# A change to a kernel

A Trainium2 kernel in Tile. Each change is traced through the code before it is run; then its result is given, and at the end why.

## The inputs

From the reference program:

~~~python
D_MODEL = 1024
BATCH = 1
SEQ = 1024
DEPTH = 1
GDN_HEAD_K = 128
GDN_HEAD_V = 128
GDN_HEADS = D_MODEL // GDN_HEAD_V
GDN_CONV = 4
GDN_CHUNK = 64
GDN_QK_DIM = GDN_HEADS * GDN_HEAD_K
GDN_V_DIM = GDN_HEADS * GDN_HEAD_V
GDN_CONV_DIM = 2 * GDN_QK_DIM + GDN_V_DIM
ATT_HEAD_DIM = 128
ATT_HEADS = D_MODEL // ATT_HEAD_DIM
ATT_KV_HEADS = 2
ATT_Q_DIM = ATT_HEADS * ATT_HEAD_DIM
ATT_KV_DIM = ATT_KV_HEADS * ATT_HEAD_DIM
IDX_HEADS = 8
IDX_DIM = 64
TOPK_MAX = 256
Q_BLOCK = 128
ROPE_THETA = 500000.0
ROPE_FRACTION = 4
D_FF = 4 * D_MODEL
EPS = 1e-6
IN_SPLITS = (GDN_CONV_DIM, GDN_V_DIM, GDN_HEADS, GDN_HEADS,
             ATT_Q_DIM, ATT_KV_DIM, ATT_KV_DIM,
             IDX_HEADS * IDX_DIM, IDX_DIM, IDX_HEADS,
             D_MODEL, D_MODEL)
IN_PROJ_DIM = (GDN_CONV_DIM + GDN_V_DIM + 2 * GDN_HEADS + ATT_Q_DIM + 2 * ATT_KV_DIM
               + IDX_HEADS * IDX_DIM + IDX_DIM + IDX_HEADS + 2 * D_MODEL)
kernel_name = "hybrid_gdn_dsa_gated_merge"
def setup_inputs(seed: int = 0) -> dict:
    key = jax.random.key(seed)
    ks = jax.random.split(key, 14)
    f32 = jnp.float32
    def gain(k, n):
        return 1.0 + 0.02 * jax.random.normal(k, (DEPTH, n), f32)
    x = jax.random.normal(ks[0], (BATCH, SEQ, D_MODEL), f32)
    norm_mix_g = gain(ks[1], D_MODEL)
    w_in = jax.random.normal(ks[2], (DEPTH, D_MODEL, IN_PROJ_DIM), f32) * D_MODEL ** -0.5
    conv_w = jax.random.normal(ks[3], (DEPTH, GDN_CONV, GDN_CONV_DIM), f32) * GDN_CONV ** -0.5
    a_log = jnp.log(jax.random.uniform(ks[4], (DEPTH, GDN_HEADS), f32, 1.0, 16.0))
    dt = jnp.exp(jax.random.uniform(ks[5], (DEPTH, GDN_HEADS), f32, math.log(1e-3), math.log(1e-1)))
    dt_bias = dt + jnp.log(-jnp.expm1(-dt))
    gdn_norm_g = gain(ks[6], GDN_HEAD_V)
    q_norm_g = gain(ks[7], ATT_HEAD_DIM)
    k_norm_g = gain(ks[8], ATT_HEAD_DIM)
    w_out = jax.random.normal(ks[9], (DEPTH, D_MODEL, D_MODEL), f32) * D_MODEL ** -0.5
    norm_mlp_g = gain(ks[10], D_MODEL)
    w_mlp_up = jax.random.normal(ks[11], (DEPTH, D_MODEL, D_FF), f32) * D_MODEL ** -0.5
    w_mlp_down = jax.random.normal(ks[12], (DEPTH, D_FF, D_MODEL), f32) * D_FF ** -0.5
    return {"x": x, "norm_mix_g": norm_mix_g, "w_in": w_in, "conv_w": conv_w,
            "a_log": a_log, "dt_bias": dt_bias, "gdn_norm_g": gdn_norm_g,
            "q_norm_g": q_norm_g, "k_norm_g": k_norm_g, "w_out": w_out,
            "norm_mlp_g": norm_mlp_g, "w_mlp_up": w_mlp_up, "w_mlp_down": w_mlp_down}
def setup_inputs(seed=0):
    import zlib
    import numpy as np
    out = dict(_drawn_inputs(seed))
    spreads = {}
    factors = {'norm_mix_g': 3.883,
     'gdn_norm_g': 8.0,
     'q_norm_g': 8.0,
     'k_norm_g': 8.0,
     'norm_mlp_g': 11.997}
    for name, (base, spread) in spreads.items():
        noise = np.random.default_rng([zlib.crc32(name.encode()), seed]).standard_normal(out[name].shape)
        drawn = base * np.exp(spread * noise) if base else spread * noise
        out[name] = __import__('jax').numpy.asarray(drawn.astype(out[name].dtype))
    for name, factor in factors.items():
        out[name] = (out[name] * factor).astype(out[name].dtype)
    return out
~~~

## The kernel

This version passes the check below. Parts that the changes do not touch are left out, as marked.

~~~python
import math
from contextlib import ExitStack
import numpy as np
import concourse.bass as bass
import concourse.tile as tile
from concourse import mybir
F32 = mybir.dt.float32
F32R = mybir.dt.float32r
BF16 = mybir.dt.bfloat16
F16 = mybir.dt.float16
I32 = mybir.dt.int32
AF = mybir.ActivationFunctionType
OP = mybir.AluOpType
AX = mybir.AxisListType
PSUM = bass.MemoryType.PSUM
DRAM = bass.MemoryType.DRAM
P = 128
S = 1024
D = 1024
NB = S // P
KT = D // P
HALF = 512
H = 8
FF = 4096
EPS = 1e-6
TOPK = 256
NEG = -1.0e30
LOW = -1.0e38
# ... lines 29 to 32 left out
C_GA = 4096
C_GB = 4104
# ... lines 35 to 37 left out
C_IQ = 5648
C_IK = 6160
C_IW = 6224
C_GATEA = 6232
C_GATEB = 7256
def body(tc, a, out, dbg=None):
    nc = tc.nc
    ctx = ExitStack()
    V, A, G, PE, SY = nc.vector, nc.scalar, nc.gpsimd, nc.tensor, nc.sync
    def pool(name, bufs=1, side=None, space=None):
        kw = {}
# ... lines 49 to 52 left out
        if space is not DRAM:
            kw["reuse_waits"] = "tile"
        es = ExitStack()
# ... lines 56 to 60 left out
    w_in = a["w_in"][0]
# ... lines 62 to 71 left out
    ident = cst.tile([P, P], F32, name="ident")
# ... lines 73 to 81 left out
    ht_hi = [[htp.tile([P, HALF], F32R, name=f"hh{k}_{h}") for h in range(2)] for k in range(KT)]
    ht_lo = [[htp.tile([P, HALF], F32R, name=f"hl{k}_{h}") for h in range(2)] for k in range(KT)]
    def rsq(pl, dst, src, n, tag):
        t = pl.tile([P, n], F32, name=tag + "t")
        V.tensor_scalar(dst.bitcast(I32), src.bitcast(I32), -0.5, float(0x5F3759DF), op0=OP.mult, op1=OP.add)
        for _ in range(3):
            V.scalar_tensor_tensor(t, dst, -0.5, src, op0=OP.mult, op1=OP.mult)
            V.tensor_tensor(t, t, dst, op=OP.mult)
            V.scalar_tensor_tensor(dst, t, 1.5, dst, op0=OP.add, op1=OP.mult)
    def split(hi, lo, src, eng=V):
        A.activation(hi, src, AF.Copy)
        eng.tensor_tensor(lo, src, hi.bitcast(F32), op=OP.subtract)
    def wunit(wp, pieces, width, zero=False, rb=2, eng=V):
        raw = wp.tile([P, KT, width], F32, name="wraw", bufs=rb)
        if zero:
            G.memset(raw, 0.0)
        for dst, src, n in pieces:
            SY.dma_start(raw[:, :, dst:dst + n], w_in[:, src:src + n].rearrange("(k p) c -> p k c", p=P))
        hi = wp.tile([P, KT, width], F32R, name="whi")
        lo = wp.tile([P, KT, width], F32R, name="wlo")
        split(hi, lo, raw, eng)
        return hi, lo
    def mm_c(ps, wh, wl, c0, half):
        n = 0
        for k in range(KT):
            h_, l_ = wh[:, k, c0:c0 + P], wl[:, k, c0:c0 + P]
            for l, r in ((h_, ht_hi[k][half]), (h_, ht_lo[k][half]), (l_, ht_hi[k][half])):
                PE.matmul(ps, l, r, start=n == 0, stop=n == 3 * KT - 1)
                n += 1
    def mm_t(ps, wh, wl, tb):
        half, o = tb // 4, (tb % 4) * P
        n = 0
        for k in range(KT):
            h_, l_ = ht_hi[k][half][:, o:o + P], ht_lo[k][half][:, o:o + P]
# ... lines 116 to 118 left out
    def norm_stats(pl, xs, n):
        ss = pl.tile([P, n], F32, name="nss")
        for i, xt in enumerate(xs):
            junk = pl.tile([P, D], F32, name="njunk")
# ... lines 123 to 128 left out
    def norm_transpose(pl, pp, xs, r, gcol, hi, lo, tag):
        ys = []
# ... lines 131 to 142 left out
    wp, wp_es = pool("wp1", bufs=2, side="right")
    n1, n1_es = pool("n1", side="right")
    pd, pd_es = pool("pd", bufs=3, space=PSUM)
# ... lines 146 to 154 left out
    g025 = cst.tile([P, 1], F32, name="g025")
    V.tensor_scalar(g025, vecs[:, 112:113], 0.25, None, op0=OP.mult)
    for half in range(2):
# ... lines 158 to 184 left out
    wh, wl = wunit(wp, [(0, C_GA, 8), (8, C_GB, 8), (16, C_IW, 8), (64, C_IK, 64)], P, zero=True, rb=1, eng=G)
    misc = ix.tile([P, S], F32, name="misc")
    for half in range(2):
        ps = pd.tile([P, HALF], F32, name="dd")
# ... lines 189 to 191 left out
    for half in range(2):
        ps = p1.tile([P, 4, P], F32, name="tp")
# ... lines 194 to 196 left out
    def rope(pl, v, tab, nb, b0, heads, hd, tag, eng=V):
# ... lines 198 to 214 left out
    for nm, src in (("ikh", khh), ("ikl", kll)):
        t = ix.tile([P, S], F32R, name=nm)
        for half in range(2):
# ... lines 218 to 232 left out
    A.activation(gt, gt, AF.Exp, scale=-1.0)
    V.tensor_scalar(gu, gt, 1.0, None, op0=OP.add)
    A.activation(gl_, gu, AF.Ln)
    V.tensor_scalar(gd, gu, -1.0, None, op0=OP.add)
    V.tensor_tensor(gt, gt, gd, op=OP.subtract)
    V.reciprocal(gu, gu)
    V.tensor_tensor(gt, gt, gu, op=OP.mult)
    V.tensor_tensor(gl_, gl_, gt, op=OP.add)
    V.scalar_tensor_tensor(gl_, gx, 0.0, gl_, op0=OP.max, op1=OP.add)
    V.scalar_tensor_tensor(gl_, gl_, -1.0, aexp[:, None, :].to_broadcast([P, NB, H]), op0=OP.mult, op1=OP.mult)
    beta = col("beta")
    A.activation(beta, mt[:, :, 8:16], AF.Exp, scale=-1.0)
    V.tensor_scalar(beta, beta, 1.0, None, op0=OP.add)
# ... lines 246 to 249 left out
    gc, ngc, eg, egl, egd = (col(n) for n in ("gc", "ngc", "eg", "egl", "egd"))
# ... lines 251 to 259 left out
    for u in range(2):
        wh, wl = wunit(wp, [(0, C_IQ + u * 256, 256)], 256, rb=1, eng=G)
        q = ix.tile([P, 6, 4, 64], F32, name="iq")
        for t2 in range(3):
            ps = pd.tile([P, 2, 256], F32, name="dd")
# ... lines 265 to 268 left out
        for qb in range(2, NB):
            n = (qb + 1) * P
            if qb % 2 == 0:
                qs = ix.tile([P, 2, 4, P], F32R, name="iqs", bufs=1)
# ... lines 273 to 278 left out
            qt = ix.tile([P, 4, P], F32R, name="iqt", bufs=2)
# ... lines 280 to 294 left out
            if u == 1:
                G.affine_select(scores[qb][:, n - P:], scores[qb][:, n - P:], pattern=[[-1, P]],
                                compare_op=OP.is_ge, fill=LOW, base=0, channel_multiplier=1)
                dump(f"score{qb}", scores[qb])
    def proj_t(c0):
        wh, wl = wunit(wp, [(0, c0, 256)], 256, rb=1, eng=G)
        t = ix.tile([P, NB, 256], F32, name="pj", bufs=2)
        for t2 in range(4):
            ps = pd.tile([P, 2, 256], F32, name="dd")
# ... lines 304 to 307 left out
    def norm_rope(t, gain):
        v = t.rearrange("p b (h d) -> p b h d", h=2)
        ss = ix.tile([P, NB, 2], F32, name="hss", bufs=2)
        for b in range(NB):
            for hh in range(2):
                junk = ix.tile([P, P], BF16, name="hj")
# ... lines 314 to 338 left out
    def topk():
# ... lines 340 to 343 left out
        chains = [(slice(0, 4), None), (slice(4, 5), 6), (slice(5, 6), 7)]
        V.memset(cand, 0.0)
        for bit in range(31, -1, -1):
            for cs, act in chains:
# ... lines 348 to 350 left out
                if act is None:
                    for qb in range(2, 6):
                        junk = scp.tile([P, S], F16, name="tkeq")
                        V.tensor_scalar(junk[:, :(qb + 1) * P], scores[qb], cand[:, qb - 2:qb - 1], None,
                                        op0=OP.is_ge, op1=OP.add, accum_out=cnt[:, qb - 2:qb - 1])
                    lim, cmp = float(TOPK), OP.is_ge
                else:
                    n = (act + 1) * P
                    junk = scp.tile([P, S], F16, name="tkcm")
                    A.activation(junk[:, :n], scores[act], AF.Sign, scale=-1.0, bias=cand[:, cs],
                                 accum_out=cnt[:, cs])
                    lim, cmp = float(n - 2 * TOPK), OP.is_le
                if bit == 31:
                    V.tensor_scalar(thr[:, cs].bitcast(I32), cnt[:, cs], lim, -1.0, op0=cmp, op1=OP.add)
                else:
                    V.tensor_scalar(tmp[:, cs], cnt[:, cs], lim, float(1 << bit), op0=cmp, op1=OP.mult)
                    V.tensor_tensor(thr[:, cs].bitcast(I32), thr[:, cs].bitcast(I32), tmp[:, cs],
                                    op=OP.bitwise_xor)
            yield
        nxt = scp.tile([P, 2, 2], F32, name="nxt")
        for qb in (6, 7):
            n = (qb + 1) * P
            c = qb - 2
            junk = scp.tile([P, S], F16, name="tkeq")
            V.tensor_scalar(junk[:, :n], scores[qb], thr[:, c:c + 1], None,
                            op0=OP.is_gt, op1=OP.add, accum_out=cnt[:, c:c + 1])
            yield
            for p_, c0 in enumerate((0, HALF)):
                c1 = min(n, c0 + HALF)
                big = scp.tile([P, HALF], F32, name="tkcm")
                V.tensor_scalar(big[:, :c1 - c0], scores[qb][:, c0:c1], thr[:, c:c + 1], BIG,
                                op0=OP.is_le, op1=OP.mult)
                V.tensor_tensor_reduce(out=big[:, :c1 - c0], in0=scores[qb][:, c0:c1], in1=big[:, :c1 - c0],
                                       op0=OP.add, op1=OP.min, scale=1.0, scalar=BIG,
                                       accum_out=nxt[:, p_, c - 4:c - 3])
            yield
        V.tensor_tensor(nxt[:, 0], nxt[:, 0], nxt[:, 1], op=OP.min)
        nxt = nxt[:, 0]
        tm, ti, ni = tmp[:, 4:6], thr[:, 4:6].bitcast(I32), nxt.bitcast(I32)
        V.tensor_scalar(tm, cnt[:, 4:6], float(TOPK), -1.0, op0=OP.is_ge, op1=OP.mult)
        V.tensor_tensor(ni, ni, ti, op=OP.bitwise_xor)
        V.tensor_tensor(ni, ni, tm, op=OP.bitwise_and)
        V.tensor_tensor(ti, ti, ni, op=OP.bitwise_xor)
        need = scp.tile([P, 6], F32, name="need")
        for qb in range(2, NB):
            V.tensor_scalar(junk[:, :(qb + 1) * P], scores[qb], thr[:, qb - 2:qb - 1], None,
                            op0=OP.is_gt, op1=OP.add, accum_out=cnt[:, qb - 2:qb - 1])
        V.tensor_scalar(need, cnt, -1.0, float(TOPK), op0=OP.mult, op1=OP.add)
        for qb in range(2, NB):
            n = (qb + 1) * P
            th = thr[:, qb - 2:qb - 1]
            eq = scp.tile([P, S], F16, name="tkeq")
            cum = scp.tile([P, S], F16, name="tkcm")
            V.tensor_scalar(eq[:, :n], scores[qb], th, None, op0=OP.is_equal)
            V.tensor_tensor_scan(cum[:, :n], eq[:, :n], eq[:, :n], 0.0, op0=OP.add, op1=OP.max)
            V.scalar_tensor_tensor(cum[:, :n], cum[:, :n], need[:, qb - 2:qb - 1], eq[:, :n],
                                   op0=OP.is_le, op1=OP.mult)
            V.scalar_tensor_tensor(eq[:, :n], scores[qb], th, cum[:, :n], op0=OP.is_gt, op1=OP.add)
            V.tensor_scalar(masks[qb], eq[:, :n], -1.0, -NEG, op0=OP.add, op1=OP.mult)
            dump(f"mask{qb}", masks[qb])
            yield
    for qb in range(2):
        if qb:
            G.memset(masks[qb][:, :P], 0.0)
        G.tensor_copy(masks[qb][:, qb * P:], cmask)
    tk = topk()
    def tk_step(n):
        for _ in range(n):
            next(tk, None)
    p1_es.close()
    pd_es.close()
    OG = dr.tile([H, P, S], F32, name="OG")
    ZA = [dr.tile([NB, 4, 32, 32], F32, name=f"ZA{h}") for h in range(H)]
    ZU = [dr.tile([NB * 4, 8, 4, 32], F32, name=f"ZU{h}") for h in range(H)]
    wp, wp_es = pool("wp2", bufs=2, side="right")
    gp, gp_es = pool("gp", side="right")
    pd, pd_es = pool("pd2", bufs=2, space=PSUM)
    pt, pt_es = pool("pt2", bufs=2, space=PSUM)
# ... lines 429 to 650 stand in the diff
        es.close()
    OA = dr.tile([H, P, S], F32, name="OA")
    M1 = dr.tile([H, P, S], F32, name="M1")
    SG = dr.tile([H, P, S], F32, name="SG")
    ka, ka_es = pool("ka", side="right")
    ap, ap_es = pool("ap4", side="right")
    pS, pS_es = pool("pS4", bufs=2, space=PSUM)
    pT, pT_es = pool("pT4", bufs=2, space=PSUM)
    pO, pO_es = pool("pO4", bufs=1, space=PSUM)
    kTh = [ka.tile([P, S], F32R, name=f"kTh{g}") for g in range(2)]
    kTl = [ka.tile([P, S], F32R, name=f"kTl{g}") for g in range(2)]
    vh = ka.tile([P, NB, 256], F32R, name="vh")
    vl = ka.tile([P, NB, 256], F32R, name="vl")
    for half in range(2):
        bs = slice(half * 4, half * 4 + 4)
        t = ap.tile([P, 4, 256], F32, name="gog", bufs=1)
        SY.dma_start(t, KD.rearrange("(b p) c -> p b c", p=P)[:, bs, :])
        for g in range(2):
            ps = pT.tile([P, 4, P], F32, name="pt")
            for i in range(4):
                PE.transpose(ps[:, i, :], t[:, i, g * P:(g + 1) * P], ident)
            hs = slice(half * HALF, (half + 1) * HALF)
            split(kTh[g][:, hs], kTl[g][:, hs], ps.rearrange("p a b -> p (a b)"))
# ... lines 674 to 676 left out
    def attend(qb, g):
        n = (qb + 1) * P
        ql = ap.tile([P, 4, P], F32, name="ql", bufs=2)
        SY.dma_start(ql, QD[qb * P:(qb + 1) * P, g * HALF:(g + 1) * HALF].rearrange("p (h d) -> p h d", h=4))
        ps = pT.tile([P, 4, P], F32, name="pt")
        for i in range(4):
            PE.transpose(ps[:, i, :], ql[:, i, :], ident)
# ... lines 684 to 687 left out
        for i in range(4):
            pi = ap.tile([P, S], F32, name="pr", bufs=5)
            mx = ap.tile([P, 2], F32, name="mx", bufs=4)
            for c, c0 in enumerate(range(0, n, HALF)):
                c1 = min(n, c0 + HALF)
                s_ = pS.tile([P, HALF], F32, name="s")[:, :c1 - c0]
# ... lines 694 to 696 left out
                V.tensor_tensor_reduce(out=pi[:, c0:c1], in0=s_, in1=masks[qb][:, c0:c1], op0=OP.add, op1=OP.max,
                                       scale=P ** -0.5, scalar=LOW, accum_out=mx[:, c:c + 1])
            nm = ap.tile([P, 2], F32, name="nm", bufs=4)
            V.tensor_scalar(nm[:, 0:1], mx[:, 0:1], mx[:, 1:2] if n > HALF else mx[:, 0:1], -1.0,
                            op0=OP.max, op1=OP.mult)
            A.activation(pi[:, :n], pi[:, :n], AF.Exp, bias=nm[:, 0:1], accum_out=nm[:, 1:2])
            V.reciprocal(mx[:, 0:1], nm[:, 1:2])
            V.tensor_scalar(pi[:, :n], pi[:, :n], mx[:, 0:1], None, op0=OP.mult)
            pr.append(pi)
        o_ = pO.tile([P, 4, P], F32, name="o")
        of = o_.rearrange("p a b -> p (a b)")
        for kb in range(qb + 1):
            ps = pT.tile([P, 4, P], F32, name="pt")
            for i in range(4):
                PE.transpose(ps[:, i, :], pr[i][:, kb * P:(kb + 1) * P], ident)
            ph = ap.tile([P, HALF], F32R, name="ph", bufs=2)
            pl = ap.tile([P, HALF], F32R, name="pl", bufs=2)
# ... lines 714 to 719 left out
        A.activation(oa, o_, AF.Copy)
        SY.dma_start(OA[4 * g:4 * g + 4, :, qb * P:(qb + 1) * P].rearrange("h p c -> p h c"), oa)
    def gates(h):
        def tiles(c0):
            wh, wl = wunit(wp, [(0, c0 + h * P, P)], P)
            for half in range(2):
                ps = pd.tile([P, HALF], F32, name="dd")
# ... lines 727 to 731 left out
        og = ap.tile([P, S], F32, name="gog", bufs=1)
        SY.dma_start(og, OG[h])
        for half, hs, ps, th in tiles(C_GZ):
            V.scalar_tensor_tensor(zz[:, hs], th, 1.0, ps, op0=OP.add, op1=OP.mult)
            V.tensor_tensor(zz[:, hs], zz[:, hs], og[:, hs], op=OP.mult)
        for half, hs, ps, th in tiles(C_GATEA):
            V.scalar_tensor_tensor(zz[:, hs], th, 1.0, zz[:, hs], op0=OP.add, op1=OP.mult)
        SY.dma_start(M1[h], zz)
        for half, hs, ps, th in tiles(C_GATEB):
# ... lines 741 to 751 left out
    for es in (pO_es, pT_es, pS_es, pd_es, ap_es, ka_es, wp_es, mk_es, ht_es):
        es.close()
    xp, xp_es = pool("xp", side="left")
# ... lines 755 to 758 left out
    pd, pd_es = pool("pd5", bufs=4, space=PSUM)
    woh, wol = [], []
    for k in range(KT):
        raw = wo.tile([P, D], F32, name="wor", bufs=2)
        SY.dma_start(raw, w_out[k * P:(k + 1) * P, :])
        woh.append(wo.tile([P, D], F32R, name=f"woh{k}"))
        wol.append(wo.tile([P, D], F32R, name=f"wol{k}"))
# ... lines 766 to 768 left out
    def merge_out(tb):
        ts = slice(tb * P, (tb + 1) * P)
        SY.dma_start(x1[tb], x[ts, :])
        tiles = []
        for nm, src in (("mo", OA), ("ms", SG), ("mm", M1)):
# ... lines 774 to 777 left out
        V.tensor_tensor(o_, o_, s_, op=OP.mult)
        V.tensor_tensor(o_, o_, m_, op=OP.add)
# ... lines 780 to 782 left out
        for c in range(2):
            cs = slice(c * HALF, (c + 1) * HALF)
            ps = pd.tile([P, HALF], F32, name="dd")
# ... lines 786 to 790 left out
            V.tensor_tensor(x1[tb][:, cs], x1[tb][:, cs], ps, op=OP.add)
    def norm2(half, tmp, pp):
        for k in range(KT):
            h2h[k, half] = h2p[half].tile([P, HALF], F32R, name=f"h2h{k}_{half}")
            h2l[k, half] = h2p[half].tile([P, HALF], F32R, name=f"h2l{k}_{half}")
        xs = x1[half * 4:half * 4 + 4]
        r = norm_stats(tmp, xs, 4)
        norm_transpose(tmp, pp, xs, r, 104, [h2h[k, half] for k in range(KT)],
                       [h2l[k, half] for k in range(KT)], "tp")
# ... lines 800 to 817 left out
    for fc in range(FF // (FC * P)):
        hid = {}
        for f in range(FC):
            f0 = (fc * FC + f) * P
            raw = mp.tile([P, KT, P], F32, name="ur", bufs=2)
            SY.dma_start(raw, w_up[:, f0:f0 + P].rearrange("(k p) c -> p k c", p=P))
            uh = mp.tile([P, KT, P], F32R, name="uh", bufs=2)
            ul = mp.tile([P, KT, P], F32R, name="ul", bufs=2)
            split(uh, ul, raw)
            for half in range(2):
                ps = pu.tile([P, HALF], F32, name="up")
                n = 0
                for k in range(KT):
                    for l, r in ((uh, h2h), (uh, h2l), (ul, h2h)):
                        PE.matmul(ps, l[:, k, :], r[k, half], start=n == 0, stop=n == 3 * KT - 1)
                        n += 1
                rl = mp.tile([P, HALF], F32, name="rl", bufs=2)
                A.activation(rl, ps, AF.Relu)
                A.activation(rl, rl, AF.Square)
                hh_ = mp.tile([P, HALF], F32R, name="hidh", bufs=10)
                hl_ = mp.tile([P, HALF], F32R, name="hidl", bufs=10)
                split(hh_, hl_, rl)
                hid[f, half] = (hh_, hl_)
        for c in range(2):
            cs = slice(c * HALF, (c + 1) * HALF)
            dw = []
            for f in range(FC):
                f0 = (fc * FC + f) * P
                raw = mp.tile([P, HALF], F32, name="dr", bufs=3)
                SY.dma_start(raw, w_down[f0:f0 + P, cs])
                dh = mp.tile([P, HALF], F32R, name="dh", bufs=6)
                dl = mp.tile([P, HALF], F32R, name="dl", bufs=6)
                split(dh, dl, raw)
                dw.append((dh, dl))
            for tb in range(NB):
                half, o0 = tb // 4, (tb % 4) * P
                ps = pw.tile([P, HALF], F32, name="dn")
                n = 0
                for f in range(FC):
                    hh_, hl_ = (t[:, o0:o0 + P] for t in hid[f, half])
                    dh, dl = dw[f]
                    for l, r in ((hh_, dh), (hh_, dl), (hl_, dh)):
                        PE.matmul(ps, l, r, start=n == 0, stop=n == 3 * FC - 1)
                        n += 1
                V.tensor_tensor(x1[tb][:, cs], x1[tb][:, cs], ps, op=OP.add)
                if fc == FF // (FC * P) - 1:
# ... lines 864 to 869 stand in the diff
    i = np.arange(P)
    c["c_triu"] = (i[:, None] <= i[None, :]).astype(np.float32)
    c["c_mask"] = np.where(i[None, :] <= i[:, None], 0.0, NEG).astype(np.float32)
    fa = [float.fromhex(s) for s in (
        "0x1.0p+0", "0x1.c2ef76p-2", "0x1.8d275ep-3", "0x1.5dc95ap-4", "0x1.341190p-5", "0x1.0f5386p-6",
        "0x1.ddee9cp-8", "0x1.a4ee40p-9", "0x1.72ba44p-10", "0x1.46831ap-11", "0x1.1f91f0p-12",
        "0x1.fa8b84p-14", "0x1.be2188p-15", "0x1.88ec22p-16", "0x1.5a0f4ep-17", "0x1.30c94ep-18")]
    def table(f):
        ang = np.arange(S, dtype=np.float32)[:, None] * np.array(f, np.float32)[None, :]
        cs, sn = np.cos(ang), np.sin(ang)
        t = np.stack([np.concatenate([cs, cs], 1), np.concatenate([-sn, sn], 1)]).astype(np.float32)
        return np.ascontiguousarray(t.reshape(2, NB, P, -1).transpose(2, 0, 1, 3))
    c["c_ropea"] = table(fa)
    c["c_ropei"] = table(fa[::2])
# ... lines 884 to 887 left out
    c["c_xinit"] = xi.reshape(P, 8, 32)
    return c
_INS = ["x", "norm_mix_g", "w_in", "conv_w", "a_log", "dt_bias", "gdn_norm_g", "q_norm_g", "k_norm_g",
        "w_out", "norm_mlp_g", "w_mlp_up", "w_mlp_down"]
def kernel(**inputs):
    import concourse.bacc as bacc
    from concourse.bass_utils import run_bass_kernel_spmd
# ... lines 895 to 897 left out
    host.update(constants())
    for n, v in host.items():
        v = np.ascontiguousarray(v)
        arrays[f"in_{n}_dram"] = v
        aps[n] = nc.dram_tensor(f"in_{n}_dram", v.shape, mybir.dt.from_np(v.dtype), kind="ExternalInput").ap()
    o = nc.dram_tensor("out_0_dram", (1, S, D), F32, kind="ExternalOutput").ap()
# ... lines 904 to 907 left out
~~~

## The check

Each version is built for the chip and then run in the instruction-level simulator with its race detector on. The run must end, and the outputs must be finite and agree with the reference within bounds. A version can fail by a data race, a semaphore race, a deadlock, NaN or inf, wrong values, a read of memory that it has not written, or a refusal by the build. The simulator fills memory that was never written with NaN and refuses most reads of bytes that still belong to an earlier tile. Tile gives a tile its slot at its first write; tiles of one tag take their slots in the order in which the code first writes them, while other ready work may be reordered; a deadlock over slots is found when the kernel is built. The race detector takes semaphore waits and drains, with what follows from them, as order. Queue order serves between TensorE's matmuls and transposes, except in the row-tile case below; on another engine it does not order a compute instruction's write after an earlier compute instruction's read, whatever the distance. It also counts as data races, when nothing orders them, two engines on one PSUM bank and 32-partition quadrant, reads included; two matmuls from different row tiles of one tiling mode into one bank and quadrant; and two Pool instructions in which different Q7 cores both read or both write the same 16 partitions, the cores being counted from each operand's start partition. A wait on an engine's compute instruction covers its earlier compute instructions. Most reads of SBUF or PSUM bytes last written under another tensor's name are refused, padding included.

## Change 1, to the kernel above

~~~diff
--- before.py
+++ after.py
@@ -429,222 +429,377 @@
     pc, pc_es = pool("pc2", bufs=2, space=PSUM)
     po, po_es = pool("po2", bufs=1, space=PSUM)
     pj_, pj_es = pool("pj2", bufs=1, space=PSUM)
+    wv = Weave(tc)
+    V_, A_, G_, PE_, SY_ = (wv.engine(e, n) for e, n in ((V, "V"), (A, "A"), (G, "G"), (PE, "PE"), (SY, "SY")))
     blk = lambda t, b: t[:, b * P:(b + 1) * P]
-    def conv_silu2(ct, name, bufs):
-        wh, wl = wunit(wp, [(0, ct * P, P)], P)
-        u = gp.tile([P, 3 + S], F32, name="cu", bufs=2)
-        G.memset(u[:, 0:3], 0.0)
+    st = [dict() for _ in range(H)]
+    units = [(h, c) for h in range(H) for c in "kqv"]
+    ctile = {"q": 0, "k": 8, "v": 16}
+    raws, whl, cus = {}, {}, {}
+    def load(u):
+        h, c = units[u]
+        ct = ctile[c] + h
+        raws[u] = wp.tile([P, KT, P], F32, name="wraw")
+        SY_.dma_start(raws[u], w_in[:, ct * P:(ct + 1) * P].rearrange("(k p) c -> p k c", p=P))
+    def weights():
+        for u in range(2):
+            load(u)
+        for u in range(len(units)):
+            yield
+            if u > 1:
+                yield ("dense", u - 2)
+            yield "A"
+            hi = wp.tile([P, KT, P], F32R, name="whi")
+            lo = wp.tile([P, KT, P], F32R, name="wlo")
+            A_.activation(hi, raws[u], AF.Copy)
+            yield
+            yield "V"
+            V_.tensor_tensor(lo, raws[u], hi.bitcast(F32), op=OP.subtract)
+            whl[u] = hi, lo
+            yield
+            wv.done("w", u)
+            if u + 2 < len(units):
+                load(u + 2)
+    def dense():
+        for u in range(len(units)):
+            yield ("w", u)
+            if u > 1:
+                yield ("conv", u - 2)
+            hi, lo = whl[u]
+            cu = gp.tile([P, 3 + S], F32, name="cu", bufs=2)
+            cus[u] = cu
+            G_.memset(cu[:, 0:3], 0.0)
+            wv.add(3, conv(u))
+            for half in range(2):
+                ps = pd.tile([P, HALF], F32, name="dd")
+                n = 0
+                for k in range(KT):
+                    h_, l_ = hi[:, k, :], lo[:, k, :]
+                    for l, r in ((h_, ht_hi[k][half]), (h_, ht_lo[k][half]), (l_, ht_hi[k][half])):
+                        PE_.matmul(ps, l, r, start=n == 0, stop=n == 3 * KT - 1)
+                        n += 1
+                        yield 0.0
+                cus[u, half] = ps
+                wv.done("half", (u, half))
+            wv.done("dense", u)
+    def conv(u):
+        h, c = units[u]
+        ct = ctile[c] + h
+        cu = cus[u]
         for half in range(2):
-            ps = pd.tile([P, HALF], F32, name="dd")
-            mm_c(ps, wh, wl, 0, half)
-            A.activation(u[:, 3 + half * HALF:3 + (half + 1) * HALF], ps, AF.Copy)
+            yield ("half", (u, half))
+            yield 0.2
+            A_.activation(cu[:, 3 + half * HALF:3 + (half + 1) * HALF], cus[u, half], AF.Copy)
         cw = [vecs[:, j * 24 + ct:j * 24 + ct + 1] for j in range(4)]
-        o = gp.tile([P, S], F32, name=name, bufs=bufs)
-        A.activation(o, u[:, 0:S], AF.Copy, scale=cw[0])
+        if c == "k" and h > 2:
+            yield ("out", h - 3)
+        if c == "q" and h > 1:
+            yield ("scan", h - 2)
+        if c == "v" and h:
+            yield ("values", h - 1)
+        yield
+        o = gp.tile([P, S], F32, name={"k": "kt", "q": "qt", "v": "t4"}[c], bufs={"k": 3, "q": 2, "v": 1}[c])
+        A_.activation(o, cu[:, 0:S], AF.Copy, scale=cw[0])
         for j in range(1, 4):
-            V.scalar_tensor_tensor(o, u[:, j:j + S], cw[j], o, op0=OP.mult, op1=OP.add)
-        A.activation(u[:, 0:S], o, AF.Tanh, scale=0.5)
-        V.scalar_tensor_tensor(o, u[:, 0:S], 1.0, o, op0=OP.add, op1=OP.mult)
-        return o
+            yield
+            yield "V"
+            V_.scalar_tensor_tensor(o, cu[:, j:j + S], cw[j], o, op0=OP.mult, op1=OP.add)
+        yield
+        yield "A"
+        A_.activation(cu[:, 0:S], o, AF.Tanh, scale=0.5)
+        yield
+        yield "V"
+        V_.scalar_tensor_tensor(o, cu[:, 0:S], 1.0, o, op0=OP.add, op1=OP.mult)
+        yield
+        wv.done("conv", u)
+        st[h][c + "t"] = o
+        wv.add(2, {"k": keys, "q": queries, "v": values}[c](h))
+    def rsq_w(dst, src, n, tag):
+        t = gp.tile([P, n], F32, name=tag + "t")
+        V_.tensor_scalar(dst.bitcast(I32), src.bitcast(I32), -0.5, float(0x5F3759DF), op0=OP.mult, op1=OP.add)
+        for _ in range(3):
+            yield
+            V_.scalar_tensor_tensor(t, dst, -0.5, src, op0=OP.mult, op1=OP.mult)
+            yield
+            V_.tensor_tensor(t, t, dst, op=OP.mult)
+            yield
+            V_.scalar_tensor_tensor(dst, t, 1.5, dst, op0=OP.add, op1=OP.mult)
     def keys(h):
-        kt = conv_silu2(8 + h, "kt", 3)
+        kt = st[h]["kt"]
         kd = gp.tile([P, NB, P], F32, name="kd", bufs=3)
         es = gp.tile([P, NB, P], F32, name="es", bufs=3)
         am = gp.tile([P, NB, P], F32, name="am", bufs=2)
+        um = gp.tile([P, NB, P], F32, name="um", bufs=3)
         kss = gp.tile([P, NB], F32, name="kss", bufs=2)
-        grams = []
+        if h > 2:
+            yield ("scan", h - 3)
+        if h > 1:
+            yield ("join", h - 2)
         for half in range(2):
             ps = pt.tile([P, 4, P], F32, name="tt")
             for i in range(4):
-                PE.transpose(ps[:, i, :], blk(kt, half * 4 + i), ident)
+                PE_.transpose(ps[:, i, :], blk(kt, half * 4 + i), ident)
+            yield
             for i in range(4):
                 b = half * 4 + i
                 junk = gp.tile([P, P], BF16, name="gj")
-                A.activation(junk, ps[:, i, :], AF.Square, accum_out=kss[:, b:b + 1])
-                A.activation(kd[:, b, :], ps[:, i, :], AF.Copy, scale=egd[:, b, h:h + 1])
+                A_.activation(junk, ps[:, i, :], AF.Square, accum_out=kss[:, b:b + 1])
+                A_.activation(kd[:, b, :], ps[:, i, :], AF.Copy, scale=egd[:, b, h:h + 1])
+                if i % 2:
+                    yield
+        for half in range(2):
             ps = pt.tile([P, 4, P], F32, name="tt")
             for i in range(4):
                 b = half * 4 + i
-                PE.transpose(ps[:, i, :], gc[:, b, h:h + 1].to_broadcast([P, P]), ident)
+                PE_.transpose(ps[:, i, :], gc[:, b, h:h + 1].to_broadcast([P, P]), ident)
+            yield
             hs = slice(half * 4, half * 4 + 4)
             for i in range(4):
                 b = half * 4 + i
-                A.activation(es[:, b, :], ps[:, i, :], AF.Abs, bias=ngc[:, b, h:h + 1])
-            A.activation(es[:, hs, :], es[:, hs, :], AF.Exp, scale=-1.0)
+                A_.activation(es[:, b, :], ps[:, i, :], AF.Abs, bias=ngc[:, b, h:h + 1])
+                if i % 2:
+                    yield
+            A_.activation(es[:, hs, :], es[:, hs, :], AF.Exp, scale=-1.0)
         rk = gp.tile([P, NB], F32, name="rk", bufs=2)
         ke = gp.tile([P, NB], F32, name="ke", bufs=2)
-        V.tensor_scalar(ke, kss, 4 * EPS, None, op0=OP.add)
-        rsq(gp, rk, ke, NB, "rk")
+        V_.tensor_scalar(ke, kss, 4 * EPS, None, op0=OP.add)
+        yield
+        yield from rsq_w(rk, ke, NB, "rk")
         ck = gp.tile([P, NB], F32, name="ck", bufs=2)
-        av = gp.tile([P, NB], F32, name="av", bufs=2)
-        nb_ = gp.tile([P, NB], F32, name="nb", bufs=2)
-        V.tensor_tensor(av, rk, beta[:, :, h], op=OP.mult)
-        V.tensor_tensor(ck, rk, av, op=OP.mult)
-        V.tensor_scalar(av, av, 0.5, None, op0=OP.mult)
-        V.scalar_tensor_tensor(nb_, ck, -1.0, eg[:, :, h], op0=OP.mult, op1=OP.mult)
+        av = gp.tile([P, NB], F32, name="av", bufs=3)
+        nb_ = gp.tile([P, NB], F32, name="nb", bufs=3)
+        yield
+        V_.tensor_tensor(av, rk, beta[:, :, h], op=OP.mult)
+        yield
+        V_.tensor_tensor(ck, rk, av, op=OP.mult)
+        V_.tensor_scalar(av, av, 0.5, None, op0=OP.mult)
+        yield
+        V_.scalar_tensor_tensor(nb_, ck, -1.0, eg[:, :, h], op0=OP.mult, op1=OP.mult)
         for half in range(2):
             ps = pt.tile([P, 4, P], F32, name="tt")
             for i in range(4):
                 b = half * 4 + i
-                PE.matmul(ps[:, i, :], blk(kt, b), blk(kt, b), start=True, stop=True)
+                PE_.matmul(ps[:, i, :], blk(kt, b), blk(kt, b), start=True, stop=True)
+            yield
             for i in range(4):
                 b = half * 4 + i
-                V.scalar_tensor_tensor(am[:, b, :], ps[:, i, :], ck[:, b:b + 1], es[:, b, :],
-                                       op0=OP.mult, op1=OP.mult)
+                V_.scalar_tensor_tensor(am[:, b, :], ps[:, i, :], ck[:, b:b + 1], es[:, b, :],
+                                        op0=OP.mult, op1=OP.mult)
+                if i % 2:
+                    yield
         for half in range(2):
             hs = slice(half * 4, half * 4 + 4)
-            G.affine_select(es[:, hs, :], es[:, hs, :], pattern=[[0, 4], [1, P]], compare_op=OP.is_ge,
-                            fill=0.0, base=0, channel_multiplier=-1)
+            G_.affine_select(es[:, hs, :], es[:, hs, :], pattern=[[0, 4], [1, P]], compare_op=OP.is_ge,
+                             fill=0.0, base=0, channel_multiplier=-1)
+        yield
+        st[h].update(kd=kd, aq=es, am=am, av=av, nb=nb_, um=um)
+        wv.done("keys", h)
         for q in range(4):
-            SY.dma_start(ZA[h][:, q].rearrange("n r c -> r n c"),
-                         am[32 * q:32 * q + 32, :, 32 * q:32 * q + 32])
-        um = gp.tile([P, NB, P], F32, name="um", bufs=3)
+            SY_.dma_start(ZA[h][:, q].rearrange("n r c -> r n c"),
+                          am[32 * q:32 * q + 32, :, 32 * q:32 * q + 32])
+        yield
         sa = um.rearrange("p n c -> p (n c)").rearrange("p (r c) -> p r c", r=32)
         for r in range(4):
-            SY.dma_start(sa[32 * r:32 * r + 32], ZA[h].rearrange("n q r c -> (n q) r c"))
+            SY_.dma_start(sa[32 * r:32 * r + 32], ZA[h].rearrange("n q r c -> (n q) r c"))
         sx = gp.tile([P, 8, 32], F32, name="sx", bufs=1)
         stmp = gp.tile([P, 8, 32], F32, name="stmp", bufs=1)
-        SY.dma_start(sx, a["c_xinit"])
+        if h:
+            yield ("zu", h - 1)
+        SY_.dma_start(sx, a["c_xinit"])
+        yield
         for j in range(31):
             w, m = j // 4 + 1, 31 - j
-            G.tensor_tensor(stmp[:, :w, :m], sx[:, :w, j:j + 1].to_broadcast([P, w, m]),
-                            sa[:, j + 1:, j][:, None, :].to_broadcast([P, w, m]), op=OP.mult)
-            G.tensor_tensor(sx[:, :w, j + 1:], sx[:, :w, j + 1:], stmp[:, :w, :m], op=OP.subtract)
+            G_.tensor_tensor(stmp[:, :w, :m], sx[:, :w, j:j + 1].to_broadcast([P, w, m]),
+                             sa[:, j + 1:, j][:, None, :].to_broadcast([P, w, m]), op=OP.mult)
+            G_.tensor_tensor(sx[:, :w, j + 1:], sx[:, :w, j + 1:], stmp[:, :w, :m], op=OP.subtract)
+            yield
         for r in range(4):
-            SY.dma_start(ZU[h][:, :, r, :], sx[32 * r:32 * r + 32])
-        return dict(kt=kt, kd=kd, aq=es, am=am, av=av, nb=nb_, sx=sx, um=um)
-    def join(h, st):
-        am = st["am"]
-        um = st["um"]
-        G.memset(um, 0.0)
+            SY_.dma_start(ZU[h][:, :, r, :], sx[32 * r:32 * r + 32])
+        G_.memset(um, 0.0)
+        yield
+        wv.done("zu", h)
         zu = ZU[h].rearrange("(n q) k r c -> q (k r) n c", q=4)
         for q in range(4):
-            SY.dma_start(um[32 * q:32 * q + 32, :, 32 * q:32 * q + 32], zu[q])
+            SY_.dma_start(um[32 * q:32 * q + 32, :, 32 * q:32 * q + 32], zu[q])
+        yield
+        wv.add(1, join(h))
+    def join(h):
+        if h:
+            yield ("join", h - 1)
+        am, um = st[h]["am"], st[h]["um"]
         t64 = gp.tile([96, NB, 64], F32, name="t64", bufs=1)
-        V.memset(t64[0:32, :, 32:64], 0.0)
+        V_.memset(t64[0:32, :, 32:64], 0.0)
         for q, o in ((0, 0), (1, 32), (2, 0)):
-            V.transpose(t64[32 * q:32 * q + 32, :, o:o + 32], um[32 * q:32 * q + 32, :, 32 * q:32 * q + 32])
+            V_.transpose(t64[32 * q:32 * q + 32, :, o:o + 32], um[32 * q:32 * q + 32, :, 32 * q:32 * q + 32])
+        yield
         ys = gp.tile([P, NB, 32], F32, name="ys", bufs=1)
         yp = pj_.tile([P, NB, 32], F32, name="jj")
         for p_ in range(2):
             lo_, hi_ = slice(64 * p_, 64 * p_ + 32), slice(64 * p_ + 32, 64 * p_ + 64)
             for b in range(NB):
-                PE.matmul(yp[lo_, b, :], am[hi_, b, lo_], um[hi_, b, hi_], start=True, stop=True,
-                          tile_position=(64 * p_ + 32, 64 * p_))
+                PE_.matmul(yp[lo_, b, :], am[hi_, b, lo_], um[hi_, b, hi_], start=True, stop=True,
+                           tile_position=(64 * p_ + 32, 64 * p_))
+        yield
         for p_ in range(2):
             lo_ = slice(64 * p_, 64 * p_ + 32)
-            A.activation(ys[lo_], yp[lo_], AF.Copy)
+            A_.activation(ys[lo_], yp[lo_], AF.Copy)
+        yield
         xp = pj_.tile([P, NB, 32], F32, name="jj")
         for p_ in range(2):
             lo_ = slice(64 * p_, 64 * p_ + 32)
             for b in range(NB):
-                PE.matmul(xp[lo_, b, :], t64[lo_, b, 0:32], ys[lo_, b, :], start=True, stop=True,
-                          tile_position=(64 * p_, 64 * p_))
+                PE_.matmul(xp[lo_, b, :], t64[lo_, b, 0:32], ys[lo_, b, :], start=True, stop=True,
+                           tile_position=(64 * p_, 64 * p_))
         for b in range(NB):
-            PE.matmul(xp[32:64, b, :], ys[0:32, b, :], t64[0:32, b, 0:32], start=True, stop=True,
-                      tile_position=(0, 32))
+            PE_.matmul(xp[32:64, b, :], ys[0:32, b, :], t64[0:32, b, 0:32], start=True, stop=True,
+                       tile_position=(0, 32))
+        yield
         for p_ in range(2):
             lo_, hi_ = slice(64 * p_, 64 * p_ + 32), slice(64 * p_ + 32, 64 * p_ + 64)
-            A.activation(um[lo_, :, hi_], xp[lo_], AF.Copy, scale=-1.0)
-        A.activation(t64[32:64, :, 0:32], xp[32:64], AF.Copy, scale=-1.0)
+            A_.activation(um[lo_, :, hi_], xp[lo_], AF.Copy, scale=-1.0)
+        A_.activation(t64[32:64, :, 0:32], xp[32:64], AF.Copy, scale=-1.0)
+        yield
         y6 = gp.tile([64, NB, 64], F32, name="y6", bufs=1)
         yp = pj_.tile([P, NB, 64], F32, name="jj")
         for b in range(NB):
-            PE.matmul(yp[0:64, b, :], am[64:128, b, 0:64], um[64:128, b, 64:128], start=True, stop=True,
-                      tile_position=(64, 0))
-        A.activation(y6, yp[0:64], AF.Copy)
+            PE_.matmul(yp[0:64, b, :], am[64:128, b, 0:64], um[64:128, b, 64:128], start=True, stop=True,
+                       tile_position=(64, 0))
+        yield
+        A_.activation(y6, yp[0:64], AF.Copy)
+        yield
         xp = pj_.tile([P, NB, 64], F32, name="jj")
         for b in range(NB):
-            PE.matmul(xp[0:64, b, :], t64[0:64, b, :], y6[:, b, :], start=True, stop=True, tile_position=(0, 0))
-        A.activation(um[0:64, :, 64:128], xp[0:64], AF.Copy, scale=-1.0)
-    def queries_values(h, st):
-        kt, aq, av = st["kt"], st["aq"], st["av"]
-        qt = conv_silu2(h, "qt", 2)
+            PE_.matmul(xp[0:64, b, :], t64[0:64, b, :], y6[:, b, :], start=True, stop=True, tile_position=(0, 0))
+        yield
+        A_.activation(um[0:64, :, 64:128], xp[0:64], AF.Copy, scale=-1.0)
+        yield
+        wv.done("join", h)
+        wv.add(0, scan(h))
+    def queries(h):
+        qt = st[h]["qt"]
+        yield ("keys", h)
+        if h > 1:
+            yield ("out", h - 2)
+        kt, aq = st[h]["kt"], st[h]["aq"]
         qss = gp.tile([P, NB], F32, name="qss", bufs=2)
         for half in range(2):
             hs = slice(half * 4, half * 4 + 4)
             ps = pt.tile([P, 4, P], F32, name="tt")
             for i in range(4):
-                PE.transpose(ps[:, i, :], blk(qt, half * 4 + i), ident)
+                PE_.transpose(ps[:, i, :], blk(qt, half * 4 + i), ident)
+            yield
             for i in range(4):
                 b = half * 4 + i
                 junk = gp.tile([P, P], BF16, name="gj")
-                A.activation(junk, ps[:, i, :], AF.Square, accum_out=qss[:, b:b + 1])
+                A_.activation(junk, ps[:, i, :], AF.Square, accum_out=qss[:, b:b + 1])
+                if i % 2:
+                    yield
             ps = pt.tile([P, 4, P], F32, name="tt")
             for i in range(4):
                 b = half * 4 + i
-                PE.matmul(ps[:, i, :], blk(kt, b), blk(qt, b), start=True, stop=True)
-            V.tensor_tensor(aq[:, hs, :], ps, aq[:, hs, :], op=OP.mult)
-        vt = conv_silu2(16 + h, "t4", 1)
+                PE_.matmul(ps[:, i, :], blk(kt, b), blk(qt, b), start=True, stop=True)
+            yield
+            V_.tensor_tensor(aq[:, hs, :], ps, aq[:, hs, :], op=OP.mult)
+            yield
+        st[h]["qss"] = qss
+        wv.done("queries", h)
+    def values(h):
+        vt = st[h]["vt"]
+        yield ("keys", h)
+        if h > 1:
+            yield ("out", h - 2)
+        av = st[h]["av"]
         vv = gp.tile([P, NB, P], F32, name="vv", bufs=2)
         for half in range(2):
             ps = pt.tile([P, 4, P], F32, name="tt")
             for i in range(4):
-                PE.transpose(ps[:, i, :], blk(vt, half * 4 + i), ident)
+                PE_.transpose(ps[:, i, :], blk(vt, half * 4 + i), ident)
+            yield
             for i in range(4):
                 b = half * 4 + i
-                A.activation(vv[:, b, :], ps[:, i, :], AF.Copy, scale=av[:, b:b + 1])
-        st.update(qt=qt, qss=qss, vv=vv)
-    def scan(h, d):
-        kt, kd, aq, vv, qt, um, nb_, qss = (d[k] for k in ("kt", "kd", "aq", "vv", "qt", "um", "nb", "qss"))
+                A_.activation(vv[:, b, :], ps[:, i, :], AF.Copy, scale=av[:, b:b + 1])
+                if i % 2:
+                    yield
+        st[h]["vv"] = vv
+        wv.done("values", h)
+    def scan(h):
+        yield ("queries", h)
+        yield ("values", h)
+        if h:
+            yield ("scan", h - 1)
+        d = st[h]
+        kt, kd, aq, vv, qt, um, nb_ = (d[k] for k in ("kt", "kd", "aq", "vv", "qt", "um", "nb"))
         oo = vv
         oss = gp.tile([P, NB], F32, name="oss", bufs=2)
-        st = None
+        d["oss"] = oss
+        sta = None
         for b in range(NB):
             p_o = po.tile([P, 2, P], F32, name="oo")
             if b:
                 p_ks = pc.tile([P, P], F32, name="cc")
-                PE.matmul(p_ks, blk(kt, b), st, start=True, stop=True)
-                PE.matmul(p_o[:, 0, :], blk(qt, b), st, start=True, stop=True)
+                PE_.matmul(p_ks, blk(kt, b), sta, start=True, stop=True)
+                PE_.matmul(p_o[:, 0, :], blk(qt, b), sta, start=True, stop=True)
+                yield
                 r = gp.tile([P, P], F32, name="sr", bufs=1)
-                V.scalar_tensor_tensor(r, p_ks, nb_[:, b:b + 1], vv[:, b, :], op0=OP.mult, op1=OP.add)
+                V_.scalar_tensor_tensor(r, p_ks, nb_[:, b:b + 1], vv[:, b, :], op0=OP.mult, op1=OP.add)
                 qs = gp.tile([P, P], F32, name="sqs", bufs=1)
-                A.activation(qs, p_o[:, 0, :], AF.Copy, scale=eg[:, b, h:h + 1])
+                A_.activation(qs, p_o[:, 0, :], AF.Copy, scale=eg[:, b, h:h + 1])
+                yield
             else:
                 r = vv[:, b, :]
             p_v = pc.tile([P, P], F32, name="cc")
-            PE.matmul(p_v, um[:, b, :], r, start=True, stop=True)
+            PE_.matmul(p_v, um[:, b, :], r, start=True, stop=True)
+            yield
             vn = gp.tile([P, P], F32, name="svn", bufs=2)
-            A.activation(vn, p_v, AF.Copy)
+            A_.activation(vn, p_v, AF.Copy)
+            yield
             if b < NB - 1:
                 p_s = pc.tile([P, P], F32, name="cc")
-                PE.matmul(p_s, kd[:, b, :], vn, start=True, stop=True)
+                PE_.matmul(p_s, kd[:, b, :], vn, start=True, stop=True)
+            PE_.matmul(p_o[:, 1, :], aq[:, b, :], vn, start=True, stop=True)
+            yield
+            if b < NB - 1:
                 sn = gp.tile([P, P], F32, name="sst", bufs=2)
                 if b:
-                    V.scalar_tensor_tensor(sn, st, egl[:, b, h:h + 1], p_s, op0=OP.mult, op1=OP.add)
+                    V_.scalar_tensor_tensor(sn, sta, egl[:, b, h:h + 1], p_s, op0=OP.mult, op1=OP.add)
                 else:
-                    V.tensor_copy(sn, p_s)
-                st = sn
-            PE.matmul(p_o[:, 1, :], aq[:, b, :], vn, start=True, stop=True)
+                    V_.tensor_copy(sn, p_s)
+                sta = sn
             if b:
-                V.tensor_tensor(oo[:, b, :], p_o[:, 1, :], qs, op=OP.add)
+                V_.tensor_tensor(oo[:, b, :], p_o[:, 1, :], qs, op=OP.add)
             else:
-                V.tensor_copy(oo[:, b, :], p_o[:, 1, :])
+                V_.tensor_copy(oo[:, b, :], p_o[:, 1, :])
+            yield
             junk = gp.tile([P, P], BF16, name="gj")
-            A.activation(junk, oo[:, b, :], AF.Square, accum_out=oss[:, b:b + 1])
+            A_.activation(junk, oo[:, b, :], AF.Square, accum_out=oss[:, b:b + 1])
+        wv.done("scan", h)
+        wv.add(4, output(h))
+    def output(h):
+        yield 0.5
+        oss, qss, oo, og = (st[h][k] for k in ("oss", "qss", "vv", "kt"))
         fo = gp.tile([P, NB], F32, name="fo", bufs=2)
         fe = gp.tile([P, NB], F32, name="fe", bufs=2)
-        V.tensor_scalar(fe, qss, 4 * EPS, 128 * EPS, op0=OP.add, op1=OP.mult)
-        V.scalar_tensor_tensor(fe, oss, 1.0 / P, fe, op0=OP.mult, op1=OP.add)
-        rsq(gp, fo, fe, NB, "fo")
-        for b in range(NB):
-            V.tensor_scalar(oo[:, b, :], oo[:, b, :], fo[:, b:b + 1], None, op0=OP.mult)
-        og = kt
+        V_.tensor_scalar(fe, qss, 4 * EPS, 128 * EPS, op0=OP.add, op1=OP.mult)
+        yield
+        V_.scalar_tensor_tensor(fe, oss, 1.0 / P, fe, op0=OP.mult, op1=OP.add)
+        yield
+        yield from rsq_w(fo, fe, NB, "fo")
+        yield
+        V_.tensor_tensor(oo, oo, fo[:, :, None].to_broadcast([P, NB, P]), op=OP.mult)
+        yield
         for half in range(2):
-            ps = pc.tile([P, 4, P], F32, name="cc")
-            for i in range(4):
-                PE.transpose(ps[:, i, :], oo[:, half * 4 + i, :], ident)
-            A.activation(og[:, half * HALF:(half + 1) * HALF], ps.rearrange("p a b -> p (a b)"), AF.Copy, scale=g025)
-        SY.dma_start(OG[h], og)
-    states = []
-    for i in range(H + 2):
-        if i > 1:
-            scan(i - 2, states[i - 2])
-        if i < H:
-            states.append(keys(i))
-        if 0 < i <= H:
-            join(i - 1, states[i - 1])
-            queries_values(i - 1, states[i - 1])
+            ps = pt.tile([P, 4, P], F32, name="tt")
+            for i in range(4):
+                PE_.transpose(ps[:, i, :], oo[:, half * 4 + i, :], ident)
+            yield
+            A_.activation(og[:, half * HALF:(half + 1) * HALF], ps.rearrange("p a b -> p (a b)"), AF.Copy, scale=g025)
+            yield
+        SY_.dma_start(OG[h], og)
+        yield
+        wv.done("out", h)
+    wv.add(1, weights())
+    wv.add(9, dense())
+    wv.run()
     tk_step(100)
     sc_es.close()
     for es in (pj_es, po_es, pc_es, pt_es, gp_es):
@@ -864,6 +1019,86 @@
                     SY.dma_start(out[tb * P:(tb + 1) * P, cs], x1[tb][:, cs])
     for es in (pw_es, pu_es, mp_es, h2b_es, h2a_es, xp_es, dr_es, cst_es):
         es.close()
+class Weave:
+    def __init__(self, tc):
+        self.tc, self.now, self.idle, self.t = tc, 0.0, 0.0, 0.0
+        self.busy, self.last, self.ev, self.chains = {}, {}, {}, []
+    def engine(self, eng, name):
+        return _Ordered(self, eng, name)
+    def add(self, prio, gen):
+        self.chains.append([prio, len(self.chains), gen, self.now, None, self.now])
+    def done(self, *key):
+        self.ev[key] = self.now
+    def issue(self, name, ins, dur, lat):
+        prev = self.last.get(name)
+        if prev is not None:
+            self.tc.add_manual_dep(ins.ins, prev, mybir.DependencyInfo(
+                mybir.DependencyClass.NoSync, mybir.DependencyReason.DATA), reason="order")
+        self.last[name] = ins.ins.name
+        end = max(self.busy.get(name, 0.0), self.now) + dur
+        self.busy[name] = end
+        if name == "PE":
+            self.now = end
+        self.t = max(self.t, end + lat)
+        return ins
+    def run(self):
+        while self.chains:
+            best, soon = None, None
+            for c in self.chains:
+                if isinstance(c[4], tuple):
+                    if c[4] not in self.ev:
+                        continue
+                    c[3] = max(c[3], self.ev[c[4]])
+                    c[4] = None
+                elif c[4] is not None:
+                    c[3] = max(c[3], self.busy.get(c[4], 0.0))
+                    c[4] = None
+                if c[3] <= self.now + 1e-6:
+                    if best is None or c[:2] < best[:2]:
+                        best = c
+                elif soon is None or c[3] < soon:
+                    soon = c[3]
+            if best is None:
+                assert soon is not None, [c[4] for c in self.chains]
+                self.idle += soon - self.now
+                self.now = soon
+                continue
+            self.t = self.now
+            y = next(best[2], "end")
+            if y == "end":
+                self.chains = [c for c in self.chains if c is not best]
+            elif y is None:
+                best[3] = self.t
+            elif isinstance(y, float):
+                best[3] = max(self.now + y, self.now)
+            else:
+                best[3] = self.now
+                best[4] = y
+class _Ordered:
+    def __init__(self, wv, eng, name):
+        self.wv, self.eng, self.name = wv, eng, name
+    def __getattr__(self, op):
+        f = getattr(self.eng, op)
+        name, wv = self.name, self.wv
+        def call(*args, **kw):
+            ins = f(*args, **kw)
+            o = args[0] if args else kw["out"]
+            n = 1
+            for d in o.shape[1:]:
+                n *= d
+            if name == "PE":
+                fast = op == "matmul" and args[1].dtype == F32R
+                if op == "matmul" and "tile_position" in kw:
+                    return wv.issue(name, ins, 0.03, 0.25)
+                return wv.issue(name, ins, (n * (0.417 if fast else 0.835) + 2.5) / 1e3, 0.25)
+            if name == "SY":
+                return wv.issue(name, ins, 0.5, 3.5)
+            if name == "A":
+                return wv.issue(name, ins, 0.13 + n / 1200 + (0.1 if "accum_out" in kw else 0), 0.15)
+            if name == "V":
+                return wv.issue(name, ins, 0.07 + n / 960, 0.12)
+            return wv.issue(name, ins, 0.1 + n * (2.2 if op == "tensor_tensor" else 1.0) / 1200, 0.15)
+        return call
 def constants():
     c = {}
     c["c_ident"] = np.eye(P, dtype=np.float32)
~~~

### Trace

1. Inventory.
- Hunk 1 replaces `conv_silu2`, `keys`, `join`, `queries_values`, `scan` and their `for i in range(H + 2)` loop with generators run by `Weave`. Pools touched: `wp` (`wraw`, `whi`, `wlo`), `gp` tags, PSUM tags `dd`, `tt`, `cc`, `oo`, `jj`, and DRAM `ZA`, `ZU`, `OG`. `av` and `nb` go from 2 to 3 buffers. The output transposes move from `cc` to `tt`. The eight `fo` scalings become one broadcast multiply. `memset(um)` moves from `join` to `keys`.
- Hunk 2 adds `Weave` and `_Ordered`, which record NoSync edges per engine.

2. Scheduler mechanics. `issue` calls `add_manual_dep(ins.ins, prev, ...)` with the new instruction first and the earlier name second. Is the edge reversed? The documented form is from_inst, to_inst.name, and `issue_after` describes its edge as going to the earlier instruction from the later ones. The later one therefore waits and no edge points forward. NoSync removes no wait; Tile still derives data waits from tile accesses.

So the program is a serial emission order with each of the five queues pinned to it. A slot cycle needs one thing: a tile's first write emitted before the last access of the tile whose slot it takes. Each tag but `gj`, `fo` and `fe` is tested for that.

3. Weights and dense. `load(0)` and `load(1)` fill both `wraw` slots; `load(2)` follows `wv.done("w", 0)`, after A and V read `raws[0]`. The last is `u = 21`, which loads 23. `whi`/`wlo` have 2 buffers: unit 2 yields `("dense", 0)` first, after the matmuls of unit 0. Closed.
`cu`, 2 buffers: dense 2 yields `("conv", 0)`, whose `done` follows the last read `cu[:, 0:S]`.
`dd`, 2 buffers: unit 1 half 0 needs the reader of unit 0 half 0. `conv(0)` is added before the matmuls, waits on `("half", (0, 0))`, sleeps 0.2 and then emits the copy; half 1 takes 24 x 0.216 = 5.2 on the model clock, so the priority 3 copy goes out in that time. No other wait in `conv` precedes the two copies. Closed.

4. Event cycles. Could `run` reach its assert? Units run k, q, v per head. Conv k of h waits on `out h-3`, conv q on `scan h-2`, conv v on `values h-1`. `keys(h)` waits on `scan h-3`, `join h-2`, `zu h-1`; `queries` and `values` wait on `keys h` and `out h-2`; `scan(h)` on `queries h`, `values h`, `scan h-1`. For h = 5 every wait names head 5's own earlier unit or a smaller head, and head 0 has no head waits. At h = 7 conv v is unit 23, whose dense waits on conv 21. The graph is acyclic.

5. `gp` tags with several buffers.
- `kt` 3: conv k waits on `("out", h - 3)`, after the `OG` DMA that reads it.
- `qt` 2: `("scan", h - 2)`. `t4` 1: `("values", h - 1)`.
- `kd`, `es`, `um`, `av`, `nb` 3: `("scan", h - 3)` precedes their first writes; a `tile()` call alone takes no slot.
- `am` 2 and the small `kss`, `rk`, `ke`, `ck`: `("join", h - 2)`.
- `vv`, `qss` 2: `("out", h - 2)`. `oss` 2: scan h needs `queries h`, which needs `out h-2`.
- `sx`, `stmp` 1: `("zu", h - 1)` follows the ZU DMAs.
- `t64`, `ys`, `y6`, `jj` 1: joins are chained.
- `sr`, `sqs`, `svn`, `sst`: scans are chained, and each reader is emitted before the write that reuses its slot.

6. `rkt` and `fot` have one slot and no event. Could two `rsq_w` runs overlap? Two k units are three dense units apart, at least 31 on the model clock, while `keys` reaches the end of `rsq_w` in about half that. When gates delay both, they wait on successive scans or joins, which are themselves serial. Outputs are started by serial scans of roughly 18 or more, and `fot` is finished a few units after its start. No overlap appears.

7. `tt`, 2 slots, shared by `keys`, `queries`, `values`, `output`. Each user holds one tile at a time, so two users cannot jam. Three holders could, if the third's read precedes on A the last reads of both others. `keys(h)`, `queries(h)` and `values(h)` of one head exclude each other partly: the latter two wait on `("keys", h)`, and conv v ends about 10 after conv q. `keys(h+1)` comes at least 30 after `keys(h)`. PE is the bottleneck: about 31 dense plus 9 other per head. `queries(h)`, gated by `out h-2`, lands near its natural time, so the phases are mostly separate. A hold lasts about 2. Even with three, the earlier holders' second batches tend to go out about when the third's read does. Residual risk, not closed by an event, only by timing.

8. PSUM `cc`, `oo`. In block 1: `p_ks` read by V, `p_v` read by A, `p_s` written after `p_ks` was read; the next `p_ks` follows A's read of `p_v`. `p_o` of block b+1 is written after the V read of block b. `p_o[:, 1, :]` shares a bank with A's read of `p_o[:, 0, :]`; Tile serializes same-bank pairs of two engines. Starting the second half clears bits, not data, as the Trainium skill's PSUM page says, and nothing accumulates. Banks: 2+2+2+1+1 = 8.

9. `jj` row tiles. Writes from row tiles 32 and 96 go to quadrants 0 and 2; the next tile's from 0, 64 and (0, 32) go to quadrants 0, 2 and 1. Between tiles stand the A copies that release the slot and that PE waits for. The added yields put other matmuls between, into other tiles and so other banks. No row-tile clash.

10. Data flow. `um` is written whole by the `sa` DMAs, read by G in the 31 steps, zeroed by G, then its diagonal blocks are loaded: zero precedes the DMAs as before. `affine_select` on `es` precedes `done("keys")`, so `queries` multiplies the masked values. `og = kt` is written in `output`, after scan h and queries h. `fo[:, :, None].to_broadcast([P, NB, P])` matches `oo`, all SBUF, legal for VectorE. `lo` subtracts `hi.bitcast(F32)` as `split` did. Added bytes: `av` and `nb`, 32 each per partition.

11. Names. `Weave` is a module global resolved at call time; closures run inside `wv.run()` before `wp`, `pd` or others are rebound in the printed lines. Each wrapped call passes its output positionally, so `args[0].shape` exists; `ins.ins` follows the builder's return, which printed lines do not show otherwise.

12. Weighing. Nothing found is certain to fail. The leading possible fault is a slot deadlock on `tt` with three holders (D), kept apart only by model timing; behind it a builder objection to the wrappers. The riskiest new access is reuse of `kt` as `og`, closed by `yield ("out", h - 3)` in `conv`. The forecast is that it passes.

Verdict before the run: it passes the check (chance of passing: 77 in 100).

### Result

The version passed the check.

## Why change 1 passed

A near version deadlocked:

~~~text
DeadlockException: Deadlock detected!
Tile nb_4316 (needed by I-4326, InstTensorScalarPtr from kernel.py::1080) is waiting for a slot of tag 'nb' (without tag= or offset=, a tile's tag is its name) of pool 'gp' (bufs=2); all of that tag's slots are held by nb_3347, nb_3765.
If the tiles on a line above must be live at the same time, raise bufs= for their tag or give some of them another tag.
  line 1135, in kernel: with tile.TileContext(nc) as tc:
~~~

From that version to this one:

~~~diff
--- before.py
+++ after.py
@@ -496,4 +496,6 @@
         if c == "q" and h > 1:
             yield ("scan", h - 2)
+        if c == "v" and h:
+            yield ("values", h - 1)
         yield
         o = gp.tile([P, S], F32, name={"k": "kt", "q": "qt", "v": "t4"}[c], bufs={"k": 3, "q": 2, "v": 1}[c])
@@ -565,6 +567,6 @@
         yield from rsq_w(rk, ke, NB, "rk")
         ck = gp.tile([P, NB], F32, name="ck", bufs=2)
-        av = gp.tile([P, NB], F32, name="av", bufs=2)
-        nb_ = gp.tile([P, NB], F32, name="nb", bufs=2)
+        av = gp.tile([P, NB], F32, name="av", bufs=3)
+        nb_ = gp.tile([P, NB], F32, name="nb", bufs=3)
         yield
         V_.tensor_tensor(av, rk, beta[:, :, h], op=OP.mult)
@@ -677,4 +679,6 @@
         qt = st[h]["qt"]
         yield ("keys", h)
+        if h > 1:
+            yield ("out", h - 2)
         kt, aq = st[h]["kt"], st[h]["aq"]
         qss = gp.tile([P, NB], F32, name="qss", bufs=2)
~~~

The easiest break is a V-written tile whose last read is emitted after the next write into its slot. `issue` chains every V instruction to the one before it, so a write that waits for a slot blocks a later V read that would free it.

`nb` is such a tile. `keys(h)` writes it with `V_.scalar_tensor_tensor(nb_, ck, -1.0, eg[:, :, h], ...)`. Its last reader is V in `scan(h)`, `V_.scalar_tensor_tensor(r, p_ks, nb_[:, b:b + 1], ...)`, through block 7. The gate in `keys` is `yield ("scan", h - 3)`, so heads h-2 and h-1 may still be unread when head h is written: three live tiles.

`bufs=3` on `nb` matches that gate. The near version had `bufs=2`, and its message names `nb_4316` waiting while `nb_3347` and `nb_3765` hold both slots. The waiting instruction is likely the `keys` write.

`av` gets the same count: `scan h-3` follows `values h-3`, its last reader. The added waits before `t4` and `qss` order those slots too; no run shows what each prevents alone (not run). The rule comes from the code and the message.

On a chip. No chip run of this version is shown, and a pass in the simulator leaves that open.

The trace in hindsight. The forecast was right. Step 5 decided it: it pairs `nb` at three buffers with `("scan", h - 3)`, the very pair the near version lacked. Step 12 ranks `kt` as the riskiest access, also closed by its event. It is false in calling the reuse new: the replaced `scan` already had `og = kt`.

Step 7 is false in "about 31 dense plus 9 other per head". Per head the non-dense PE work is 24 in keys, 16 in queries, 8 in values, 37 in scan and 8 in output, 93 x 0.109 = 10.2, plus 56 join matmuls x 0.03 = 1.7: about 11.9.

Steps 6 and 7 rest on model timing, a guess for `rkt`, `fot` and `tt`; no event closes them. The pass settles that no slot deadlock arises in this emission order. The `tt` deadlock named as possible is absent here.

To carry over. When a reordering pins each engine's emission order in Tile, compare every tag's buffer count with the head distance of the event gating its first write, and follow the tile to its last reader, small per-head columns included.
